# Per-token RMS scales for the attention layer's raw value projections: taken from the broadcast rstd row on the vector engine, with the prologue's wait and copy order rearranged

A Trainium2 kernel in raw Bass, reviewed for correctness before it was run.

## The reference

~~~python
import math
import jax, jax.numpy as jnp
from jax import lax
import numpy as np
D_MODEL = 1024
BATCH = 1
SEQ = 512
DEPTH = 2
N_MIXERS = 2
EXPAND = 2
D_INNER = EXPAND * D_MODEL
EPS = 1e-6
HG_DK = 128
HG_HEADS = D_INNER // HG_DK
HG_DV = D_INNER // HG_HEADS
HG_CHUNK = 32
ATT_HEAD_DIM = 128
ATT_HEADS = D_INNER // ATT_HEAD_DIM
DILATED_GROUPS = ((128, 1), (512, 4), (2048, 16))
N_GROUPS = len(DILATED_GROUPS)
ATT_BLOCK = 128
N_BUCKETS = 32
MAX_DISTANCE = 2048
N_A = (DEPTH + 1) // 2
N_B = DEPTH // 2
ATT_IN_COLS = (3 * N_GROUPS + 1) * D_INNER
HG_IN_COLS = 4 * D_INNER
kernel_name = "hgrn2_dilated_swa_interleaved_hybrid"
def rmsnorm(x, g):
    xf = x.astype(jnp.float32)
    y = xf * lax.rsqrt(jnp.mean(xf * xf, axis=-1, keepdims=True) + EPS)
    return (y * g.astype(jnp.float32)).astype(x.dtype)
def proj_cols(u, w, start, width):
    return u @ w[:, start:start + width]
def hgrn2_mixer(u, w_in, lb, norm_g, w_out):
    B, S, _ = u.shape
    W = D_INNER
    q = proj_cols(u, w_in, 0, W)
    f_pre = proj_cols(u, w_in, W, W)
    i_in = proj_cols(u, w_in, 2 * W, W)
    gate = proj_cols(u, w_in, 3 * W, W)
    f = lb + (1.0 - lb) * jax.nn.sigmoid(f_pre.astype(jnp.float32))
    log_f = jnp.log(f)
    k = 1.0 - f
    n_chunks = S // HG_CHUNK
    def chunks(t):
        t = t.astype(jnp.float32).reshape(B, n_chunks, HG_CHUNK, HG_HEADS, -1)
        return t.transpose(1, 0, 3, 2, 4)
    causal = jnp.tril(jnp.ones((HG_CHUNK, HG_CHUNK), dtype=bool))
    def step(state, xs):
        q_c, k_c, lf_c, v_c = xs
        b = jnp.cumsum(lf_c, axis=2)
        b_last = b[:, :, -1:, :]
        q_dec = q_c * jnp.exp(b)
        scores = jnp.einsum('bhcd,bhsd->bhcs', q_dec, k_c * jnp.exp(-b))
        scores = jnp.where(causal, scores, 0.0)
        o = (jnp.einsum('bhcs,bhse->bhce', scores, v_c)
             + jnp.einsum('bhcd,bhde->bhce', q_dec, state))
        state = (jnp.exp(b_last[:, :, 0, :])[..., None] * state
                 + jnp.einsum('bhcd,bhce->bhde', k_c * jnp.exp(b_last - b), v_c))
        return state, o
    s0 = jnp.zeros((B, HG_HEADS, HG_DK, HG_DV), jnp.float32)
    _, o = lax.scan(step, s0, (chunks(q), chunks(k), chunks(log_f), chunks(i_in)))
    o = o.transpose(1, 0, 3, 2, 4).reshape(B, S, HG_HEADS, HG_DV)
    o = o * lax.rsqrt(jnp.mean(o * o, axis=-1, keepdims=True) + EPS)
    o = o.reshape(B, S, D_INNER) * norm_g.astype(jnp.float32)
    y = o * jax.nn.silu(gate.astype(jnp.float32))
    return y.astype(u.dtype) @ w_out
def t5_bucket(dist):
    max_exact = N_BUCKETS // 2
    df = jnp.maximum(dist, 1).astype(jnp.float32)
    large = max_exact + (jnp.log(df / max_exact) / math.log(MAX_DISTANCE / max_exact)
                         * (N_BUCKETS - max_exact)).astype(jnp.int32)
    large = jnp.minimum(large, N_BUCKETS - 1)
    return jnp.where(dist < max_exact, dist, large)
def dilated_group(q, k, v, bias_table, window, dilation):
    B, S, H, E = q.shape
    d = dilation
    L = S // d
    n_blk = -(-L // ATT_BLOCK)
    Lp = n_blk * ATT_BLOCK
    sub_window = window // d
    def by_residue(t):
        t = t.reshape(B, L, d, H, E).transpose(0, 2, 1, 3, 4)
        return jnp.pad(t, ((0, 0), (0, 0), (0, Lp - L), (0, 0), (0, 0)))
    def banded(t):
        t = jnp.pad(t, ((0, 0), (0, 0), (ATT_BLOCK, 0), (0, 0), (0, 0)))
        t = t.reshape(B, d, n_blk + 1, ATT_BLOCK, H, E)
        return jnp.concatenate([t[:, :, :-1], t[:, :, 1:]], axis=3)
    qb = by_residue(q).reshape(B, d, n_blk, ATT_BLOCK, H, E)
    kb = banded(by_residue(k))
    vb = banded(by_residue(v))
    a = jnp.arange(ATT_BLOCK)[:, None]
    c = jnp.arange(2 * ATT_BLOCK)[None, :]
    rel = ATT_BLOCK + a - c
    band = (rel >= 0) & (rel <= sub_window)
    kpos = (jnp.arange(n_blk)[:, None, None] - 1) * ATT_BLOCK + c[None]
    mask = band[None] & (kpos >= 0)
    bucket = t5_bucket(jnp.maximum(rel, 0) * d)
    bias = bias_table[bucket].astype(jnp.float32).transpose(2, 0, 1)
    s = jnp.einsum('brnqhe,brnkhe->brnhqk', qb, kb,
                   preferred_element_type=jnp.float32) * (E ** -0.5) + bias
    s = jnp.where(mask[None, None, :, None], s, -1e30)
    m = jnp.max(s, axis=-1, keepdims=True)
    p = jnp.exp(s - m)
    den = jnp.sum(p, axis=-1)
    o = jnp.einsum('brnhqk,brnkhe->brnqhe', p, vb.astype(jnp.float32))
    o = o / den.transpose(0, 1, 2, 4, 3)[..., None]
    lse = (m[..., 0] + jnp.log(den)).transpose(0, 1, 2, 4, 3)
    o = o.reshape(B, d, Lp, H, E)[:, :, :L].transpose(0, 2, 1, 3, 4).reshape(B, S, H, E)
    lse = lse.reshape(B, d, Lp, H)[:, :, :L].transpose(0, 2, 1, 3).reshape(B, S, H)
    return o, lse
def dilated_attention_mixer(u, w_in, rel_bias, w_out):
    B, S, _ = u.shape
    W = D_INNER
    outs, lses = [], []
    for g, (window, dilation) in enumerate(DILATED_GROUPS):
        base = 3 * g * W
        q = proj_cols(u, w_in, base, W).reshape(B, S, ATT_HEADS, ATT_HEAD_DIM)
        k = proj_cols(u, w_in, base + W, W).reshape(B, S, ATT_HEADS, ATT_HEAD_DIM)
        v = proj_cols(u, w_in, base + 2 * W, W).reshape(B, S, ATT_HEADS, ATT_HEAD_DIM)
        table = rel_bias[:, g * ATT_HEADS:(g + 1) * ATT_HEADS]
        o, lse = dilated_group(q, k, v, table, window, dilation)
        outs.append(o)
        lses.append(lse)
    wts = jax.nn.softmax(jnp.stack(lses, axis=0), axis=0)
    o = jnp.einsum('gbsh,gbshe->bshe', wts, jnp.stack(outs, axis=0)).reshape(B, S, W)
    gate = proj_cols(u, w_in, 3 * N_GROUPS * W, W)
    y = o * jax.nn.silu(gate.astype(jnp.float32))
    return y.astype(u.dtype) @ w_out
def setup_inputs(seed: int = 0) -> dict:
    key = jax.random.key(seed)
    ks = jax.random.split(key, 10)
    f32 = jnp.float32
    x = jax.random.normal(ks[0], (BATCH, SEQ, D_MODEL), f32)
    ln_g = 1.0 + 0.02 * jax.random.normal(ks[1], (DEPTH, D_MODEL), f32)
    hg_w_in = jax.random.normal(ks[2], (N_A, D_MODEL, HG_IN_COLS), f32) * D_MODEL ** -0.5
    hg_lb_logits = 0.1 * jax.random.normal(ks[3], (DEPTH + 1, D_INNER), f32)
    hg_norm_g = 1.0 + 0.02 * jax.random.normal(ks[4], (N_A, D_INNER), f32)
    hg_w_out = jax.random.normal(ks[5], (N_A, D_INNER, D_MODEL), f32) * D_INNER ** -0.5
    att_w_in = jax.random.normal(ks[6], (N_B, D_MODEL, ATT_IN_COLS), f32) * D_MODEL ** -0.5
    att_w_out = jax.random.normal(ks[7], (N_B, D_INNER, D_MODEL), f32) * D_INNER ** -0.5
    rel_bias = 0.2 * jax.random.normal(ks[8], (N_BUCKETS, N_GROUPS * ATT_HEADS), f32)
    final_g = 1.0 + 0.02 * jax.random.normal(ks[9], (D_MODEL,), f32)
    return {"x": x, "ln_g": ln_g, "hg_w_in": hg_w_in, "hg_lb_logits": hg_lb_logits,
            "hg_norm_g": hg_norm_g, "hg_w_out": hg_w_out, "att_w_in": att_w_in,
            "att_w_out": att_w_out, "rel_bias": rel_bias, "final_g": final_g}
def reference(x, ln_g, hg_w_in, hg_lb_logits, hg_norm_g, hg_w_out, att_w_in, att_w_out,
              rel_bias, final_g):
    lower_bounds = jnp.cumsum(jax.nn.softmax(hg_lb_logits.astype(jnp.float32), axis=0), axis=0)
    h = x
    for i in range(DEPTH):
        u = rmsnorm(h, ln_g[i])
        j = i // N_MIXERS
        if i % N_MIXERS == 0:
            y = hgrn2_mixer(u, hg_w_in[j], lower_bounds[i], hg_norm_g[j], hg_w_out[j])
        else:
            y = dilated_attention_mixer(u, att_w_in[j], rel_bias, att_w_out[j])
        h = h + y.astype(h.dtype)
    return rmsnorm(h, final_g)
_drawn_inputs = setup_inputs
def setup_inputs(seed=0):
    import zlib
    import numpy as np
    out = dict(_drawn_inputs(seed))
    spreads = {}
    factors = {}
    for name, (base, spread) in spreads.items():
        noise = np.random.default_rng([zlib.crc32(name.encode()), seed]).standard_normal(out[name].shape)
        drawn = base * np.exp(spread * noise) if base else spread * noise
        out[name] = __import__('jax').numpy.asarray(drawn.astype(out[name].dtype))
    for name, factor in factors.items():
        out[name] = (out[name] * factor).astype(out[name].dtype)
    return out
~~~

## The kernel before

This version passed the check below.

Parts that the change does not touch are left out, as marked.

~~~python
from contextlib import ExitStack
import numpy as np
import concourse.bass as bass
from concourse import mybir
F32 = mybir.dt.float32
F32R = mybir.dt.float32r
ALU = mybir.AluOpType
ACT = mybir.ActivationFunctionType
AX = mybir.AxisListType
ds = bass.ds
P = 128
S = 512
D = 1024
W = 2048
KT = D // P
H = W // P
HQ = 4
NQ = H // HQ
ST = S // P
CH = 32
NC = P // CH
GROUPS = 3
RES = 4
BUCKETS = 32
EPS = 1e-6
QSCALE = float(P) ** -0.5
MASKED = -1e30
LN_MAX = 2.0 ** 63
SLOTS = 4
TW = 1024
BANKS = 3
EXT = 384
class Layer:
# ... lines 34 to 44 left out
    def tile(self, q, n):
# ... lines 46 to 48 left out
        return off + first, first % SLOTS, turn + first // SLOTS
    def event(self, q, n):
        first = self.event0 + n + (0 if q is None else self.pro)
        off = 0 if q is None else q * self.EV
# ... lines 53 to 65 left out
HG = Layer(0, 0, 0, 3, 1)
AT = Layer(HG.tiles, HG.events, 3 * NQ * HG.groups, 7, GROUPS)
HG_COLS = (1 * W, 0 * W, 3 * W)
AT_COLS = (0, W, 3 * W, 4 * W, 6 * W, 7 * W, 9 * W)
HG_VALUE = (2 * W,)
AT_VALUE = (2 * W, 5 * W, 8 * W)
F_, Q_, G_ = 0, 1, 2
Q0, K0, Q1, K1, Q2, K2, GA = range(7)
LINKS_HG = 4 * 5
LINKS_AT = 4 * 7
TILES = [(0, 0)] + [(b, c) for b in range(1, ST) for c in (b - 1, b)] + [(r, g) for r in range(RES) for g in (1, 2)]
NATURAL = 2 * ST - 1
BATCHES = [range(i, min(i + 4, len(TILES))) for i in range(0, len(TILES), 4)]
def program(nc, x, ln_g, hg_w_in, hg_lb, hg_norm, hg_w_out, at_w_in, at_w_out, rel_bias, final_g,
            consts, onehot, relmask, out):
    ctx = ExitStack()
    with ctx:
        def sb(name, shape, dt=F32):
            return ctx.enter_context(nc.sbuf_tensor(name, shape, dt))
        def sem(name):
            return ctx.enter_context(nc.semaphore(name))
# ... lines 87 to 90 left out
        ext_dram = nc.dram_tensor("ext_rows", [GROUPS, H, EXT], F32, kind="Internal").ap()
        bias_dram = nc.dram_tensor("bias_tiles", [H, P, 4 * P], F32, kind="Internal").ap()
        nat_dram = nc.dram_tensor("natural_stats", [2, S], F32, kind="Internal").ap()
        res_dram = nc.dram_tensor("residue_stats", [2, S], F32, kind="Internal").ap()
# ... lines 95 to 150 left out
        proj = [ctx.enter_context(nc.psum_tensor(f"proj{i}", [P, S], F32)) for i in range(BANKS)]
        inner = [ctx.enter_context(nc.psum_tensor(f"inner{i}", [P, S], F32)) for i in range(5)]
        p_sc, p_kT, p_U, p_O, p_ss = inner
        p_S = inner[0:2]
        p_T = (inner[2], inner[4])
        x_loaded = [sem(f"x_loaded{i}") for i in range(ST)]
        const_loaded = [sem(f"const_loaded{i}") for i in range(8)]
        loaded = [sem(f"loaded{i}") for i in range(SLOTS)]
        bank_free = [sem(f"bank_free{i}") for i in range(BANKS)]
        def sems(names):
            return [sem(n) for n in names.split()]
        ones_ready, ones_r_ready, eps_ready, x_T, x_copied = sems("ones_ready ones_r_ready eps_ready x_T x_copied")
        x_squared, x_rstd_step, x_rstd, diag_ready, rstd_spread = sems("x_squared x_rstd_step x_rstd diag_ready rstd_spread")
        param_T, param_ready, lb_step, lb_exp = sems("param_T param_ready lb_step lb_exp")
        ext_done, ext_ready, ext_stored, bias_stored = sems("ext_done ext_ready ext_stored bias_stored")
        sp_met, pool_met = sems("sp_met pool_met")
        hi_ready, w_ready, value_tile_done, proj_done = sems("hi_ready w_ready value_tile_done proj_done")
        raw_hi_ready, raw_ready = sems("raw_hi_ready raw_ready")
        sq_ready, sq_added, token_sums, feature_sums = sems("sq_ready sq_added token_sums feature_sums")
        rcol_step, rcol_ready, rstd_step = sems("rcol_step rcol_ready rstd_step")
        rstd_ready, u_made, u_hi_ready, u_ready = sems("rstd_ready u_made u_hi_ready u_ready")
        link_hg, link_at = sems("link_hg link_at")
        sigf_bounded, sigf_step, sigf_ready = sems("sigf_bounded sigf_step sigf_ready")
        sigma_bounded, sigma_step, sigma_ready = sems("sigma_bounded sigma_step sigma_ready")
        f_ready, lnf_ready, b_ready, eb_ready = sems("f_ready lnf_ready b_ready eb_ready")
        q_ready, keys_ready, scores_done, sT_ready = sems("q_ready keys_ready scores_done sT_ready")
        kend_ready = sem("kend_ready")
        kT_done, kT_ready, U_done, state_ready = sems("kT_done kT_ready U_done state_ready")
        squared, osq_hi_ready, osq_ready = sems("squared osq_hi_ready osq_ready")
        osum_done, orstd_step, orstd_ready = sems("osum_done orstd_step orstd_ready")
        O_done, y_made, y_hi_ready, y_ready = sems("O_done y_made y_hi_ready y_ready")
        nat_done, res_done, nat_logits = sems("nat_done res_done nat_logits")
        res_logits, nat_probs, res_probs, bias_used = sems("res_logits nat_probs res_probs bias_used")
        stat_a, stat_b, merge_in, merge_exp = sems("stat_a stat_b merge_in merge_exp")
        scaled, T_done, T_even, T_odd = sems("scaled T_done T_even T_odd")
        fin_T, fin_base, fin_sq, fin_step, fin_rstd, fin_ready = sems("fin_T fin_base fin_sq fin_step fin_rstd fin_ready")
        bias_loaded = [sem("bias_n_loaded"), sem("bias_r_loaded")]
        out_stored = [sem(f"out_stored{i}") for i in range(2 * ST)]
# ... lines 189 to 197 left out
        def wait_emptied(eng, layer, q, e):
            _, bank, before = layer.event(q, e)
            eng.wait_ge(bank_free[bank], before + 1)
        def wait_tile_done(eng, layer, q, n, last):
            if q is None:
# ... lines 203 to 211 left out
            else:
                eng.wait_ge(proj_done, layer.event(q, e)[0] + 1)
        def value_bank(layer, q, e):
            first = 0 if q is None else layer.heads
# ... lines 216 to 224 left out
        FIRST_HALVES = ST * KT // 2
# ... lines 226 to 229 left out
        def _(sp):
# ... lines 231 to 240 left out
            def load_after(layer, q, n, last):
                number, slot, _ = layer.tile(q, n)
# ... lines 243 to 259 left out
            load_x(0)
            sp.dma_start(ident[:, :], consts[:, 0:P]).then_inc(const_loaded[0], 16)
            for t in range(1, ST):
                load_x(t)
# ... lines 264 to 284 left out
            sp.wait_ge(O_done, 2 * H)
            sp.dma_start(fg_bc, final_g.rearrange("(a d) -> a d", a=1).broadcast_to([P, D])).then_inc(const_loaded[0], 16)
            for i in range(2 * ST):
                sp.wait_ge(fin_ready, i + 1)
# ... lines 289 to 294 left out
        def _(pool):
            nc.gpsimd.memset(ones[:, :], 1.0).then_inc(ones_ready, 1)
            def load_bias(g):
                pool.dma_start(bias_n[:, :], bias_dram[ds(g, 1), :, 0:2 * P].rearrange("a p n -> p (a n)"))\
# ... lines 299 to 317 left out
        def _(pe):
# ... lines 319 to 324 left out
            def head_tile(layer, q, n, half):
                number, slot, _ = layer.tile(q, n)
                _, bank, before = layer.event(q, n)
                if half == 0:
                    pe.wait_ge(w_ready, number + 1)
                    pe.wait_ge(bank_free[bank], before)
                for k in range(half * KT // 2, (half + 1) * KT // 2):
                    ins = split_matmuls(proj[bank], lambda a: w[a][:, slot, k * P:(k + 1) * P],
# ... lines 333 to 335 left out
            def values(layer, q, group, s, half):
# ... lines 337 to 339 left out
                if half == 0 and psum is proj[bank]:
                    pe.wait_ge(bank_free[bank], before)
                for i in range(2 * half, 2 * half + 2):
                    number, slot, _ = layer.tile(q, first + i)
                    if s == 0:
                        pe.wait_ge(w_ready, number + 1)
                    for k in (2 * i, 2 * i + 1):
                        if q is None and s == 0:
                            pe.wait_ge(u_ready, KT + k + 1)
                        cols = slice(s, S, RES) if group else slice(s * P, (s + 1) * P)
                        ins = split_matmuls(psum, lambda a: u[a][:, k, cols],
                                            lambda b: w[b][:, slot, (k % 2) * S:(k % 2 + 1) * S], k == 0, k == KT - 1)
                    if i == 3:
                        ins.then_inc(proj_done, 1)
                    elif s == ST - 1:
                        ins.then_inc(value_tile_done, 1)
            def value_step(layer, group, k, s):
                number, slot, _ = layer.tile(None, 4 * group + k // 2)
                e = 4 * group + s
                _, bank, before = layer.event(None, e)
                if k % 2 == 0 and s == 0:
                    pe.wait_ge(w_ready, number + 1)
                if s == 0 and layer is HG:
                    pe.wait_ge(u_ready, k + 1)
                elif s == 0 and group == 0:
                    pe.wait_ge(raw_ready, k + 1)
                if k == 0 and layer is AT and value_bank(layer, None, e) is proj[bank]:
                    pe.wait_ge(bank_free[bank], before)
                cols = slice(s, S, RES) if group else slice(s * P, (s + 1) * P)
                ins = split_matmuls(value_bank(layer, None, e), lambda a: u[a][:, k, cols],
                                    lambda b: w[b][:, slot, (k % 2) * S:(k % 2 + 1) * S], k == 0, k == KT - 1)
                if k == KT - 1:
                    ins.then_inc(proj_done, 1)
                elif k % 2 and s == ST - 1:
                    ins.then_inc(value_tile_done, 1)
            def token_sum():
                pe.wait_ge(sq_added, KT - 1)
                for i in range(2 * ST):
                    tokens = slice(i * P, (i + 1) * P) if i < ST else slice(i - ST, S, RES)
                    ins = nc.tensor.matmul(p_ss[:, i:i + 1], sq_sum[:, tokens], ones[:, 0:1], start=True, stop=True)
                ins.then_inc(token_sums, 1)
            def feature_sum():
                pe.wait_ge(rcol_step, 1)
                nc.tensor.matmul(p_ss[:, :], ones[:, :], sq_sum[:, :], start=True, stop=True).then_inc(feature_sums, 1)
            def bias_rows():
                pe.wait_ge(const_loaded[5], 16)
                pe.wait_ge(const_loaded[7], 16)
                for g in range(GROUPS):
                    nc.tensor.matmul(inner[1 + g][0:H, 0:EXT], relb_sb[:, g * H:(g + 1) * H],
                                     onehot_sb[:, g * EXT:(g + 1) * EXT], start=True, stop=True).then_inc(ext_done, 1)
            def out_column(layer, q, tile, event, c, heads):
                number, slot, _ = layer.tile(q, tile)
                _, bank, before = layer.event(q, event)
                pe.wait_ge(w_ready, number + 1)
                pe.wait_ge(bank_free[bank], before)
                for k in heads:
                    if c == 0:
                        pe.wait_ge(y_ready, (0 if layer is HG else H) + head(q, k) + 1)
# ... lines 398 to 409 left out
            def final_transpose(t, k):
                nc.tensor.transpose(final_bank(t, k // 4)[:, (k % 4) * P:(k % 4 + 1) * P],
                                    hT[:, k, t * P:(t + 1) * P], ident[:, :]).then_inc(fin_T, 1)
            def out_projection(layer, q, last):
                tile = layer.heads + (0 if last else layer.pro)
# ... lines 415 to 423 left out
            for i in range(ST * KT):
# ... lines 425 to 429 left out
                nc.tensor.transpose(inner[(i // 4) % 4][:, (i % 4) * P:(i % 4 + 1) * P],
                                    nat[t][:, k // 4, (k % 4) * P:(k % 4 + 1) * P], ident[:, :]).then_inc(x_T, 1)
            for i in (1, 2, 3):
                pe.wait_ge(const_loaded[i], 16)
            nc.tensor.transpose(proj[0][:, 0:80], prow[0:80, 0:P], ident[0:80, 0:80]).then_inc(param_T, 1)
            pe.wait_ge(diag_ready, 1)
            nc.tensor.matmul(p_ss[:, :], ones[:, :], y_f[:, :], start=True, stop=True).then_inc(rstd_spread, 1)
            pe.wait_ge(param_ready, 1)
            for k in range(KT):
# ... lines 439 to 474 left out
            def norm_sum(g):
                pe.wait_ge(osq_ready, g + 1)
                nc.tensor.matmul(p_ss[:, :], ones_r[:, :], osq["hi"], start=True, stop=False)
                nc.tensor.matmul(p_ss[:, :], ones_r[:, :], osq["lo"], start=False, stop=True).then_inc(osum_done, 1)
            def recurrence(g, h, half):
                if half == 0:
# ... lines 481 to 487 left out
            def hg_body(q, last):
                for h in range(HQ):
                    for half in range(2 * HG.per_head):
                        head_tile(HG, q, HG.per_head * h + half // 2, half % 2)
                        if h:
                            recurrence(head(q, h - 1), h - 1, half)
                for half in range(KT):
                    if last:
                        out_column(HG, q, HG.heads + half // 2, HG.heads + half, half, range(HQ - 1))
                    else:
                        values(HG, q, 0, half // 2, half % 2)
                    recurrence(head(q, HQ - 1), HQ - 1, half)
                out_projection(HG, q, last)
            quads(pe, hg_body)
            for k in range(KT):
                if k == KT - 2:
                    token_sum()
                if k == KT - 1:
                    feature_sum()
                for s in range(ST):
                    if k or s >= 2:
                        value_step(AT, 0, k, s)
            for k in range(KT):
                for s in range(ST):
                    value_step(AT, 1, k, s)
            for s in range(ST):
                for half in range(2):
                    values(AT, None, 2, s, half)
            def natural_logits(q, h):
                wait_emptied(pe, AT, q, 7 * h + K0)
                for b in range(ST):
                    lo = max(b - 1, 0) * P
                    n = (b + 1) * P - lo
                    bank = p_S[b // 2]
                    at = (b % 2) * 2 * P
                    ins = nc.tensor.matmul(bank[:, at:at + n], qk[:, 0, b * P:(b + 1) * P], qk[:, 1, lo:lo + n],
                                           start=True, stop=True)
                    if b % 2:
# ... lines 526 to 594 left out
        def _(act):
            def split_hi(layer, q, n, last):
                number, slot, use = layer.tile(q, n)
# ... lines 598 to 601 left out
                nc.scalar.activation(w["hi"][:, slot, :], raw[:, slot, :], ACT.Copy).then_inc(hi_ready, 1)
            def copy_values(layer, q, group, e):
                _, bank, _ = layer.event(q, e)
                number = layer.event(q, e)[0]
# ... lines 606 to 608 left out
                nc.scalar.activation(v_sb[group][:, s, :], value_bank(layer, q, e)[:, :], ACT.Copy,
                                     scale=cols[:, 8 + ST * group + s:9 + ST * group + s] if raw_u else 1.0)\
                    .then_inc(bank_free[bank], 1)
            def u_high(which, k):
                if which:
                    wait_tile_done(act, AT, None, 4 + k // 2, False)
                act.wait_ge(u_made, which * KT + k + 1)
                nc.scalar.activation(u["hi"][:, k, :], tmp[:, k % 2, :], ACT.Copy).then_inc(u_hi_ready, 1)
# ... lines 617 to 620 left out
            def square_column(k):
                if k >= 3:
                    act.wait_ge(sq_added, k - 2)
                nc.scalar.activation(tmp[:, k % 2, :] if k else sq_sum[:, :], hT[:, k, :], ACT.Square).then_inc(sq_ready, 1)
            def first_hi(n):
                act.wait_ge(loaded[n], 16)
                nc.scalar.activation(w["hi"][:, n, :], raw[:, n, :], ACT.Copy).then_inc(hi_ready, 1)
            nc.scalar.preload_act_table_set("natural_log_exp_and_others")
            for t in range(ST):
                act.wait_ge(x_loaded[t], 16)
                nc.scalar.activation(spare[t], nat[t], ACT.Square, accum_out=cols[:, t:t + 1]).then_inc(x_squared, 1)
            act.wait_ge(eps_ready, 1)
            act.wait_ge(x_squared, ST)
            nc.scalar.activation(cols[:, 4:8], cols[:, 0:4], ACT.Ln, scale=1.0 / D, bias=eps[:, :]).then_inc(x_rstd_step, 1)
            act.wait_ge(x_rstd_step, 1)
            nc.scalar.activation(cols[:, 8:12], cols[:, 4:8], ACT.Exp, scale=-0.5).then_inc(x_rstd, 1)
            first_hi(0)
            act.wait_ge(rstd_spread, 1)
            nc.scalar.activation(rstd[:, :], p_ss[:, :], ACT.Copy).then_inc(rstd_ready, 1)
            for k in range(KT):
                u_high(0, k)
                if k % 2 and k < KT - 1:
                    first_hi(k // 2 + 1)
            act.wait_ge(lb_step, 3)
            nc.scalar.activation(param[:, 0:3 * H], param[:, 0:3 * H], ACT.Exp).then_inc(lb_exp, 1)
            def first_value_events(layer, group):
                for i in range(3):
                    if group:
                        u_high(1, 2 * i)
                        u_high(1, 2 * i + 1)
                    split_hi(layer, None, 4 * group + i, False)
                for s in range(ST):
                    copy_values(layer, None, group, 4 * group + s)
                if group:
                    u_high(1, KT - 2)
                    u_high(1, KT - 1)
                split_hi(layer, None, 4 * group + 3, False)
            def value_events(layer, q, group, first):
                base = 4 * group + (0 if q is None else layer.heads)
                for s in range(first, ST):
                    if s == ST - 1:
                        for i in range(3):
                            split_hi(layer, q, base + i, False)
                    copy_values(layer, q, group, base + s)
                split_hi(layer, q, base + 3, False)
            act.wait_ge(ones_ready, 1)
            nc.scalar.activation(ones_r[:, :], ones[:, :], ACT.Copy).then_inc(ones_r_ready, 1)
            first_value_events(HG, 0)
            def kT_copy(g):
                act.wait_ge(kT_done, g + 1)
                nc.scalar.activation(kT[:, :, :].rearrange("p a b -> p (a b)"), p_kT[:, 0:(ST - 1) * P], ACT.Copy)\
                    .then_inc(kT_ready, 1)
            def square(g):
                act.wait_ge(O_done, g + 1)
                nc.scalar.activation(enb[:, :], p_O[:, :], ACT.Square).then_inc(squared, 1)
                act.wait_ge(squared, g + 1)
                nc.scalar.activation(osq["hi"], enb[:, :], ACT.Copy).then_inc(osq_hi_ready, 1)
            def out_rstd(g):
                act.wait_ge(osum_done, g + 1)
                nc.scalar.activation(rstd[:, :], p_ss[:, :], ACT.Ln, scale=1.0 / P, bias=eps[:, :]).then_inc(orstd_step, 1)
                act.wait_ge(orstd_step, g + 1)
                nc.scalar.activation(rstd[:, :], rstd[:, :], ACT.Exp, scale=-0.5).then_inc(orstd_ready, 1)
            def y_high(g, slot):
                act.wait_ge(y_made, g + 1)
                nc.scalar.activation(y["hi"][:, slot, :], y_f[:, :], ACT.Copy).then_inc(y_hi_ready, 1)
            def sigmoid(g):
                act.wait_ge(sigma_bounded, g + 1)
                nc.scalar.activation(eg[:, :], eg[:, :], ACT.Ln, bias=ones[:, 0:1]).then_inc(sigma_step, 1)
                act.wait_ge(sigma_step, 2 * g + 2)
                nc.scalar.activation(eg[:, :], eg[:, :], ACT.Exp, scale=-1.0).then_inc(sigma_ready, 1)
            def hg_body(q, last):
                for h in range(HQ):
# ... lines 693 to 696 left out
                    act.wait_ge(proj_done, number + 1)
                    nc.scalar.activation(ef[:, :], proj[bank][:, :], ACT.Exp, scale=-1.0).then_inc(bank_free[bank], 1)
                    act.wait_ge(sigf_bounded, g + 1)
                    nc.scalar.activation(ef[:, :], ef[:, :], ACT.Ln, bias=ones[:, 0:1]).then_inc(sigf_step, 1)
                    act.wait_ge(sigf_step, g + 1)
                    nc.scalar.activation(ef[:, :], ef[:, :], ACT.Exp, scale=-1.0).then_inc(sigf_ready, 1)
                    split_hi(HG, q, 3 * h + F_, last)
                    act.wait_ge(f_ready, g + 1)
                    nc.scalar.activation(lnf[:, :], fg[:, :], ACT.Ln).then_inc(lnf_ready, 1)
                    if h:
                        square(before)
                    act.wait_ge(b_ready, g + 1)
                    nc.scalar.activation(eb[:, :], bb[:, :], ACT.Exp).then_inc(eb_ready, 1)
                    if h:
                        out_rstd(before)
                    nc.scalar.activation(enb[:, :], bb[:, :], ACT.Exp, scale=-1.0).then_inc(eb_ready, 1)
                    split_hi(HG, q, 3 * h + Q_, last)
                    if h:
                        y_high(before, h - 1)
                    number, bank, _ = HG.event(q, 3 * h + G_)
                    act.wait_ge(proj_done, number + 1)
                    nc.scalar.activation(eg[:, :], proj[bank][:, :], ACT.Exp, scale=-1.0).then_inc(sigma_step, 1)
                    split_hi(HG, q, 3 * h + G_, last)
                    sigmoid(g)
# ... lines 721 to 723 left out
                if not last:
                    copy_values(HG, q, 0, HG.heads)
                    copy_values(HG, q, 0, HG.heads + 1)
                out_rstd(g)
                y_high(g, HQ - 1)
                if not last:
                    value_events(HG, q, 0, 2)
                for i in range(4):
                    if last:
                        raw_high(2 * i)
                        split_hi(HG, q, HG.quad_tiles(last) - 4 + i, last)
                        raw_high(2 * i + 1)
                        square_column(2 * i)
                        square_column(2 * i + 1)
                    else:
                        split_hi(HG, q, HG.quad_tiles(last) - 4 + i, last)
            quads(act, hg_body)
            act.wait_ge(token_sums, 1)
            nc.scalar.activation(cols[:, 0:2 * ST], p_ss[:, 0:2 * ST], ACT.Ln, scale=1.0 / D, bias=eps[:, :])\
                .then_inc(rcol_step, 1)
            act.wait_ge(rcol_step, 1)
            nc.scalar.activation(cols[:, 8:8 + 2 * ST], cols[:, 0:2 * ST], ACT.Exp, scale=-0.5).then_inc(rcol_ready, 1)
            act.wait_ge(feature_sums, 1)
            nc.scalar.activation(rstd[:, :], p_ss[:, :], ACT.Ln, scale=1.0 / D, bias=eps[:, :]).then_inc(rstd_step, 1)
            act.wait_ge(rstd_step, 1)
            nc.scalar.activation(rstd[:, :], rstd[:, :], ACT.Exp, scale=-0.5).then_inc(rstd_ready, 1)
            act.wait_ge(rcol_ready, 1)
            first_value_events(AT, 0)
            first_value_events(AT, 1)
            value_events(AT, None, 2, 0)
            def exps(g, first, logits, signal):
                act.wait_ge(logits, g + 1)
                for b in range(ST):
                    i = first + b
                    n = P if i == 0 else 2 * P
                    nc.scalar.activation(probs[:, i, 0:n], probs[:, i, 0:n], ACT.Exp, bias=negm[:, i:i + 1],
                                         accum_out=stat[:, i // ST, 1, b:b + 1]).then_inc(signal, 1)
            natural = [d.rearrange("k (b p) -> p (k b)", p=P) for d in (nat_dram, res_dram)]
            residue = [d.rearrange("k (i r) -> i k r", r=RES) for d in (nat_dram, res_dram)]
            def store_natural(g):
                act.wait_ge(nat_probs, 4 * g + 4)
                act.dma_start(natural[0], stat[:, 0, :, :].rearrange("p k b -> p (k b)"),
                              allow_slow_non_contiguous=True).then_inc(stat_a, 16)
            def load_natural(g):
                act.wait_ge(stat_a, 32 * g + 16)
# ... lines 769 to 772 left out
            def load_residue(g):
                act.wait_ge(stat_b, 32 * g + 16)
                act.dma_start(stat_o[:, 0, :, :].rearrange("p k b -> p (k b)"), natural[1],
                              allow_slow_non_contiguous=True).then_inc(stat_b, 16)
            def merge_exps(g):
                act.wait_ge(merge_in, g + 1)
                nc.scalar.activation(merge[:, :, :, :], both[:, :, :, :], ACT.Exp).then_inc(merge_exp, 1)
            def copy_odd(g):
                for n, b in enumerate((1, 3)):
# ... lines 782 to 785 left out
            def at_body(q, last):
                for h in range(HQ):
                    g, before = head(q, h), head(q, h - 1) if h else None
                    for i in range(7):
# ... lines 790 to 805 left out
                        if i == GA:
                            nc.scalar.activation(eg[:, :], proj[bank][:, :], ACT.Exp, scale=-1.0).then_inc(sigma_step, 1)
                            if last and h == HQ - 1:
                                store_residue(g)
# ... lines 810 to 812 left out
                        else:
# ... lines 814 to 817 left out
                            nc.scalar.activation(o, src, ACT.Copy, scale=QSCALE if i in (Q0, Q1, Q2) else 1.0)\
                                .then_inc(bank_free[bank], 1)
                            split_hi(AT, q, 7 * h + i, last)
                        if i == K1:
# ... lines 822 to 844 left out
            for t in range(ST):
                nc.scalar.activation(raw[:, t, 0:S], final_bank(t, 0)[:, :], ACT.Square,
                                     accum_out=cols[:, t:t + 1]).then_inc(fin_sq, 1)
            act.wait_ge(fin_base, 1)
            for t in range(ST):
                act.wait_ge(fin_T, second_half(t))
                nc.scalar.activation(raw[:, t, S:2 * S], final_bank(t, 1)[:, :], ACT.Square,
                                     accum_out=cols[:, 4 + t:5 + t]).then_inc(fin_sq, 1)
                act.wait_ge(fin_sq, ST + t + 1)
                nc.scalar.activation(cols[:, 8 + t:9 + t], cols[:, 4 + t:5 + t], ACT.Ln, scale=1.0 / D,
                                     bias=cols[:, t:t + 1]).then_inc(fin_step, 1)
                act.wait_ge(fin_step, t + 1)
                nc.scalar.activation(cols[:, 12 + t:13 + t], cols[:, 8 + t:9 + t], ACT.Exp, scale=-0.5).then_inc(fin_rstd, 1)
        @block.vector
        def _(dve):
            def split_lo(layer, q, n, last):
                if layer is AT and last and n + SLOTS >= layer.quad_tiles(True):
                    return
                number, slot, _ = layer.tile(q, n)
# ... lines 864 to 870 left out
            def norm(which):
                dve.wait_ge(rstd_ready, which + 1)
                for k in range(KT + 1):
                    if k < KT:
                        if k >= 2:
                            dve.wait_ge(u_ready, which * KT + k - 1)
                        nc.vector.scalar_tensor_tensor(out=tmp[:, k % 2, :], in0=hT[:, k, :],
                                                       scalar=param[:, 64 + which * KT + k:65 + which * KT + k],
                                                       in1=rstd[:, :], op0=ALU.mult, op1=ALU.mult).then_inc(u_made, 1)
                    if k:
                        dve.wait_ge(u_hi_ready, which * KT + k)
# ... lines 882 to 893 left out
            def add_squares(k):
                dve.wait_ge(sq_ready, k + 1)
                if k > 1:
                    dve.wait_ge(sq_added, k - 1)
                nc.vector.tensor_tensor(sq_sum[:, :], sq_sum[:, :], tmp[:, k % 2, :], ALU.add).then_inc(sq_added, 1)
            nc.vector.memset(eps[:, :], EPS).then_inc(eps_ready, 1)
            for i in range(2 * ST):
                t, half = i // 2, i % 2
# ... lines 902 to 936 left out
            for g in range(GROUPS):
                dve.wait_ge(ext_done, g + 1)
                nc.vector.tensor_tensor(ext_sb[:, g * EXT:(g + 1) * EXT], inner[1 + g][0:H, 0:EXT],
                                        relmask_sb[:, g * EXT:(g + 1) * EXT], ALU.add).then_inc(ext_ready, 1)
            for n in range(3):
                split_lo(HG, None, n, False)
# ... lines 943 to 946 left out
            split_lo(HG, None, 3, False)
            def gate(layer, q, h, g, event):
                _, bank, _ = layer.event(q, event)
                dve.wait_ge(sigma_ready, g + 1)
                nc.vector.tensor_tensor(sg[:, :], proj[bank][:, :], eg[:, :], ALU.mult).then_inc(bank_free[bank], 1)
            def bound(t, signal):
                nc.vector.tensor_scalar(t[:, :], t[:, :], LN_MAX, None, ALU.min).then_inc(signal, 1)
# ... lines 954 to 982 left out
            def decays(link, q, h, g, low_before):
                number, bank, _ = HG.event(q, 3 * h + Q_)
                chunk = lambda t: t[:, :].rearrange("p (b j c) -> p b j c", b=ST, j=NC)
                A = chunk(eb)[:, :, :, CH - 1:CH]
# ... lines 987 to 989 left out
                qstep = lambda r: qx[:, :, r, r - 1:NC, :]
                nc.vector.tensor_tensor(qstep(1), chunk(proj[bank]), chunk(eb), ALU.mult).then_inc(bank_free[bank], 1)
                nc.vector.reciprocal(undo[:, :, :], A[:, :, :, 0])
                nc.vector.tensor_copy(tail[:, :, 3:4], A[:, :, 3, :])
# ... lines 994 to 1021 left out
            def y_low(g, slot):
                dve.wait_ge(y_hi_ready, g + 1)
                nc.vector.tensor_tensor(y["lo"][:, slot, :], y_f[:, :], y["hi"][:, slot, :].bitcast(F32), ALU.subtract)\
                    .then_inc(y_ready, 1)
            def add_out(layer, q, event, k):
                number, bank, _ = layer.event(q, event)
                dve.wait_ge(proj_done, number + 1)
                nc.vector.tensor_tensor(hT[:, k, :], hT[:, k, :], proj[bank][:, :], ALU.add)\
                    .then_inc(bank_free[bank], 1)
            def out_shares(layer, q, last):
                tile = layer.heads + (0 if last else layer.pro)
# ... lines 1033 to 1066 left out
            def hg_body(q, last):
# ... lines 1068 to 1107 left out
                    add_out(HG, q, HG.heads + 3, 3)
                hg_output(link, g)
                y_low(g, HQ - 1)
                if last:
                    for k in range(4, KT):
                        add_out(HG, q, HG.heads + k, k)
                else:
                    for n in range(4):
                        split_lo(HG, q, HG.heads + n, last)
                if last:
                    last_shares(q)
                else:
                    out_shares(HG, q, last)
                assert links == LINKS_HG, links
            quads(dve, hg_body)
            for n in range(4):
                split_lo(AT, None, n, False)
            norm(1)
            for n in range(8, AT.pro):
                split_lo(AT, None, n, False)
            def biases(g, first, tile, done, loaded_, banks, signal, link):
                dve.wait_ge(loaded_, 16 * g + 16)
                for i in range(2):
                    dve.wait_ge(done, 2 * g + i + 1)
                    if first == 0 and i == 0:
                        nc.vector.tensor_tensor(probs[:, 0, 0:P], banks[0][:, 0:P], tile[:, P:2 * P], ALU.add)
                        ins = nc.vector.tensor_tensor(probs[:, 1, :], banks[0][:, 2 * P:4 * P], tile, ALU.add)
                    else:
                        ins = nc.vector.tensor_tensor(probs[:, first + 2 * i:first + 2 * i + 2, :],
                                                      banks[i][:, :].rearrange("p (a b) -> p a b", a=2),
                                                      tile.unsqueeze(1).broadcast_to([P, 2, 2 * P]), ALU.add)
                ins.then_inc(bias_used, 1)
                dve.wait_ge(bias_used, 2 * g + (2 if first else 1))
                if first == 0:
                    nc.vector.tensor_reduce(stat[:, 0, 0, 0:1], probs[:, 0, 0:P], AX.X, ALU.max)
                    link(nc.vector.tensor_reduce(stat[:, 0, 0, 1:ST], probs[:, 1:ST, :], AX.X, ALU.max))
                else:
                    link(nc.vector.tensor_reduce(stat[:, 1, 0, :], probs[:, ST:2 * ST, :], AX.X, ALU.max))
# ... lines 1146 to 1171 left out
            def at_output(g):
                dve.wait_ge(O_done, H + g + 1)
                nc.vector.tensor_tensor(y_f[:, :], p_O[:, :], sg[:, :], ALU.mult).then_inc(y_made, 1)
            def at_body(q, last):
                links = 0
# ... lines 1177 to 1232 left out
            dve.wait_ge(fin_sq, ST)
            nc.vector.tensor_scalar(cols[:, 0:ST], cols[:, 0:ST], 1.0 / D, EPS, ALU.mult, ALU.add).then_inc(fin_base, 1)
            for t in range(ST):
                dve.wait_ge(fin_rstd, t + 1)
# ... lines 1237 to 1262 left out
def kernel(**inputs):
# ... lines 1264 to 1274 left out
    args = [nc.dram_tensor(n, v.shape, F32, kind="ExternalInput").ap() for n, v in arrays.items()]
    out = nc.dram_tensor("out", (S, D), F32, kind="ExternalOutput").ap()
# ... lines 1277 to 1280 left out
~~~

## The change

The attention prologue projects the value groups 0 and 1 from the un-normalised residual and scales them per token when they are evacuated. The change drops the eight small PE matmuls and the extra ScalarE Ln/Exp pair that produced those per-token scales. DVE now multiplies the broadcast `rstd` row by the identity and reduces, which gives `cols[:, 8:16]` in both natural and residue order. Weight splits for tiles 4 to 6 move ahead of the rstd work, and PE's wait on a `proj` bank no longer counts group-0 events that live in `inner`, so group 1 can follow group 0 without waiting for its copies.

~~~diff
--- before.py
+++ after.py
@@ -165,9 +165,9 @@
         ext_done, ext_ready, ext_stored, bias_stored = sems("ext_done ext_ready ext_stored bias_stored")
         sp_met, pool_met = sems("sp_met pool_met")
         hi_ready, w_ready, value_tile_done, proj_done = sems("hi_ready w_ready value_tile_done proj_done")
         raw_hi_ready, raw_ready = sems("raw_hi_ready raw_ready")
-        sq_ready, sq_added, token_sums, feature_sums = sems("sq_ready sq_added token_sums feature_sums")
+        sq_ready, sq_added, feature_sums = sems("sq_ready sq_added feature_sums")
         rcol_step, rcol_ready, rstd_step = sems("rcol_step rcol_ready rstd_step")
         rstd_ready, u_made, u_hi_ready, u_ready = sems("rstd_ready u_made u_hi_ready u_ready")
         link_hg, link_at = sems("link_hg link_at")
         sigf_bounded, sigf_step, sigf_ready = sems("sigf_bounded sigf_step sigf_ready")
@@ -363,24 +363,19 @@
                     pe.wait_ge(u_ready, k + 1)
                 elif s == 0 and group == 0:
                     pe.wait_ge(raw_ready, k + 1)
                 if k == 0 and layer is AT and value_bank(layer, None, e) is proj[bank]:
-                    pe.wait_ge(bank_free[bank], before)
+                    in_inner = sum(layer.event(None, i)[1] == bank for i in range(ST))
+                    pe.wait_ge(bank_free[bank], before - in_inner)
                 cols = slice(s, S, RES) if group else slice(s * P, (s + 1) * P)
                 ins = split_matmuls(value_bank(layer, None, e), lambda a: u[a][:, k, cols],
                                     lambda b: w[b][:, slot, (k % 2) * S:(k % 2 + 1) * S], k == 0, k == KT - 1)
                 if k == KT - 1:
                     ins.then_inc(proj_done, 1)
                 elif k % 2 and s == ST - 1:
                     ins.then_inc(value_tile_done, 1)
-            def token_sum():
+            def feature_sum():
                 pe.wait_ge(sq_added, KT - 1)
-                for i in range(2 * ST):
-                    tokens = slice(i * P, (i + 1) * P) if i < ST else slice(i - ST, S, RES)
-                    ins = nc.tensor.matmul(p_ss[:, i:i + 1], sq_sum[:, tokens], ones[:, 0:1], start=True, stop=True)
-                ins.then_inc(token_sums, 1)
-            def feature_sum():
-                pe.wait_ge(rcol_step, 1)
                 nc.tensor.matmul(p_ss[:, :], ones[:, :], sq_sum[:, :], start=True, stop=True).then_inc(feature_sums, 1)
             def bias_rows():
                 pe.wait_ge(const_loaded[5], 16)
                 pe.wait_ge(const_loaded[7], 16)
@@ -499,10 +494,8 @@
                     recurrence(head(q, HQ - 1), HQ - 1, half)
                 out_projection(HG, q, last)
             quads(pe, hg_body)
             for k in range(KT):
-                if k == KT - 2:
-                    token_sum()
                 if k == KT - 1:
                     feature_sum()
                 for s in range(ST):
                     if k or s >= 2:
@@ -642,20 +635,27 @@
                 if k % 2 and k < KT - 1:
                     first_hi(k // 2 + 1)
             act.wait_ge(lb_step, 3)
             nc.scalar.activation(param[:, 0:3 * H], param[:, 0:3 * H], ACT.Exp).then_inc(lb_exp, 1)
-            def first_value_events(layer, group):
+            def first_value_events(layer):
                 for i in range(3):
-                    if group:
-                        u_high(1, 2 * i)
-                        u_high(1, 2 * i + 1)
-                    split_hi(layer, None, 4 * group + i, False)
+                    split_hi(layer, None, i, False)
                 for s in range(ST):
-                    copy_values(layer, None, group, 4 * group + s)
-                if group:
-                    u_high(1, KT - 2)
-                    u_high(1, KT - 1)
-                split_hi(layer, None, 4 * group + 3, False)
+                    copy_values(layer, None, 0, s)
+                split_hi(layer, None, 3, False)
+            def raw_value_events():
+                for i in range(ST):
+                    if i == ST - 1:
+                        for s in range(ST):
+                            copy_values(AT, None, 1, ST + s)
+                    u_high(1, 2 * i)
+                    u_high(1, 2 * i + 1)
+                    split_hi(AT, None, 4 + i, False)
+                    if i == 0:
+                        act.wait_ge(rcol_ready, 1)
+                    if i < 2:
+                        copy_values(AT, None, 0, 2 * i)
+                        copy_values(AT, None, 0, 2 * i + 1)
             def value_events(layer, q, group, first):
                 base = 4 * group + (0 if q is None else layer.heads)
                 for s in range(first, ST):
                     if s == ST - 1:
@@ -664,9 +664,9 @@
                     copy_values(layer, q, group, base + s)
                 split_hi(layer, q, base + 3, False)
             act.wait_ge(ones_ready, 1)
             nc.scalar.activation(ones_r[:, :], ones[:, :], ACT.Copy).then_inc(ones_r_ready, 1)
-            first_value_events(HG, 0)
+            first_value_events(HG)
             def kT_copy(g):
                 act.wait_ge(kT_done, g + 1)
                 nc.scalar.activation(kT[:, :, :].rearrange("p a b -> p (a b)"), p_kT[:, 0:(ST - 1) * P], ACT.Copy)\
                     .then_inc(kT_ready, 1)
@@ -737,20 +737,16 @@
                         square_column(2 * i + 1)
                     else:
                         split_hi(HG, q, HG.quad_tiles(last) - 4 + i, last)
             quads(act, hg_body)
-            act.wait_ge(token_sums, 1)
-            nc.scalar.activation(cols[:, 0:2 * ST], p_ss[:, 0:2 * ST], ACT.Ln, scale=1.0 / D, bias=eps[:, :])\
-                .then_inc(rcol_step, 1)
-            act.wait_ge(rcol_step, 1)
-            nc.scalar.activation(cols[:, 8:8 + 2 * ST], cols[:, 0:2 * ST], ACT.Exp, scale=-0.5).then_inc(rcol_ready, 1)
+            for n in range(3):
+                split_hi(AT, None, n, False)
             act.wait_ge(feature_sums, 1)
             nc.scalar.activation(rstd[:, :], p_ss[:, :], ACT.Ln, scale=1.0 / D, bias=eps[:, :]).then_inc(rstd_step, 1)
             act.wait_ge(rstd_step, 1)
             nc.scalar.activation(rstd[:, :], rstd[:, :], ACT.Exp, scale=-0.5).then_inc(rstd_ready, 1)
-            act.wait_ge(rcol_ready, 1)
-            first_value_events(AT, 0)
-            first_value_events(AT, 1)
+            split_hi(AT, None, 3, False)
+            raw_value_events()
             value_events(AT, None, 2, 0)
             def exps(g, first, logits, signal):
                 act.wait_ge(logits, g + 1)
                 for b in range(ST):
@@ -1119,10 +1115,22 @@
                 else:
                     out_shares(HG, q, last)
                 assert links == LINKS_HG, links
             quads(dve, hg_body)
-            for n in range(4):
+            for n in range(3):
                 split_lo(AT, None, n, False)
+            dve.wait_ge(rstd_ready, 2)
+            picked = (y_f, eg)
+            for i, row in enumerate((rstd[:, :].rearrange("p (t n) -> p t n", t=ST),
+                                     rstd[:, :].rearrange("p (n r) -> p r n", r=RES))):
+                nc.vector.tensor_tensor(picked[i][:, :].rearrange("p (t n) -> p t n", t=ST), row,
+                                        ident[:, :].unsqueeze(1).broadcast_to([P, ST, P]), ALU.mult).then_inc(rcol_step, 1)
+            for i in range(2):
+                dve.wait_ge(rcol_step, i + 1)
+                ins = nc.vector.tensor_reduce(cols[:, 8 + ST * i:8 + ST * (i + 1)],
+                                              picked[i][:, :].rearrange("p (t n) -> p t n", t=ST), AX.X, ALU.add)
+            ins.then_inc(rcol_ready, 1)
+            split_lo(AT, None, 3, False)
             norm(1)
             for n in range(8, AT.pro):
                 split_lo(AT, None, n, False)
             def biases(g, first, tile, done, loaded_, banks, signal, link):
~~~

## The check

The check is the build for the chip, then a run in the instruction-level simulator with its race detector on. The run must end, and the outputs must be finite and agree with the reference within bounds. The ways it can end:

A. it passes
B. a data race: two accesses to the same memory (SBUF, PSUM or DRAM) that nothing orders, a PSUM bank conflict among them
C. a semaphore race: a wait that different increments can meet, or an increment or clear that is not ordered with a wait and can change what the wait sees
D. deadlock or hang: instructions wait on each other for ever, whether the build finds the cycle, the simulator stops, or the run times out
E. NaN or inf turns up in an output or on the way
F. wrong values: finite, but they differ from the reference by more than the check allows
G. a read of memory that was never written or still holds another tile's data, or an access out of bounds
H. the build refuses the kernel: no space, an operand or instruction that the hardware rules do not allow, or a check of the builder such as low-precision accumulation
I. the chip stops the program with an error

## The review, before the run

**PSUM banks across the group 0 / group 1 boundary (highest risk).** There are eight banks, three `proj` and five `inner`, with `p_ss = inner[4]`.
- Both groups run with k outside and s inside, so each holds four live accumulators.
- Group 0 cannot be in `p_ss`, because `feature_sum` overwrites all of it before k = 7. With `in_inner` counting all four of its events, group 0 sits in `inner[0..3]`.
- Group 1 has events 4 to 7 over three rotating banks. Event 7 repeats event 4's bank, so it cannot be in `proj`; it must be in an `inner` bank. The body of `value_bank` is not shown, but only `p_ss` is left unless a live group-0 bank is taken.

**What orders PE's first group-1 write to that bank after ACT's `activation(rstd[:, :], p_ss[:, :], ACT.Ln, ...)`?**
- Before the change, s = 0..2 waited for the full `before` on `bank_free`. That covered the copies of events 1, 2, and 0 and 3. ACT issues those after the Ln, so `p_ss` was protected by implication.
- Now the waits are `before - in_inner`. Let base be the number of events on a bank before the AT layer. Event 4 waits base+1−1, event 5 base+1−1, event 6 base+2−2. All three are met by HG releases alone.
- s = 3 has no bank wait, since the `is proj[bank]` condition is false.
- `w_ready` for tile 4 comes from `split_hi(AT, None, 0)` and `split_lo(AT, None, 0)`. Both now precede the `feature_sums` and `rstd_ready` waits. Tiles 5 and 6 are the same. Only tile 7 (k = 6) follows rstd.
- `raw_ready` is waited only for group 0. PE never waits on `rstd_step`.

So PE's k = 0, s = 3 matmul into `p_ss` and ACT's read of `p_ss` have no happens-before edge. In time, PE has the four k = 7 steps and three group-1 steps in between, so the values would probably be right. A detector that follows semaphores still sees an unordered read and write of one bank. The Trainium skill's PSUM page says that TensorE writing a bank while ScalarE reads it there is a collision, which hardware does not arbitrate. If event 7 used one of `inner[0..3]` instead, it would be worse: the group-0 copies come after `u_high(1, 0)`, which waits for group 1's tile 4.

**Deadlock.** ACT waits for tile 4 in `u_high(1, 0)` before it copies group 0. PE can finish tile 4 because of the reduced waits. DVE reaches `norm(1)` after `split_lo(AT, None, 3)`, whose hi half ACT makes before `raw_value_events`. The relative order of `u_high` and `split_hi` is unchanged. No cycle found.

**Semaphores.** `rcol_step` gets two DVE increments, waited as 1 then 2. `rcol_ready` is raised once by the last reduce, and the first reduce precedes it on the same engine. Group-0 `bank_free` increments follow `rcol_ready`, which follows DVE's HG `add_out` increments, so the reduced waits are not ambiguous. Group 2's full waits still hold.

**Scratch reuse.** `y_f` was last read by ACT before `y_hi_ready`, which DVE waited for in `y_low`. `eg` was last used by `gate` on DVE. ACT's next `eg` write follows its `rcol_ready` wait. `rstd` is rewritten only after `feature_sums`, which depends on DVE's `sq_added`, behind the last `hg_output`. Safe.

**The earlier side of p_ss.** `feature_sum` waits for `sq_added`, which follows the last `out_rstd` through DVE. Safe.

**Layout and numerics.** Diagonal picking gives `rstd[t*128+p]` and `rstd[4p+r]`, matching the token slices and the scale index `8+ST*group+s`. All operands are fp32, and the broadcast and reduce forms already occur in `biases`. No uninitialised read found.

Least trust: the `before - in_inner` wait, which removed the only edge protecting `p_ss` at group 1, s = 3.

A 14%, B 76%, C 3%, D 3%, E 0.5%, F 1.5%, G 1%, H 0.5%, I 0.5%.
Forecast: B.

## The result

The version failed with a data race.

~~~text
PsumBankConflict: PSUM bank conflict (core 0): PE WRITE(inner4) and the earlier Activation READ(inner4) both use PSUM bank 7, partitions 0-31, and nothing orders them: the earlier instruction is Activation instruction #377 and engine PE is only synchronized with Activation instructions through #374. Two engines may not access one 2048-byte PSUM bank within the same 32-partition quadrant at the same time, reads included and whether or not their bytes overlap (here partitions 0-127 on Activation and 0-127 on PE): the bank is one single-ported RAM per partition and the hardware does not arbitrate. On trn2 the NEFF runs to completion and NRT reports TRAINIUM_NC_ERROR_TYPE_PSUM_COLLISION (NRT_EXEC_COMPLETED_WITH_ERR, code 1004), a colliding read can return corrupted data and a colliding Activation or DVE write is mostly dropped; measured for every pairing of a PE write, an Activation read or write and a DVE read or write in one block, clean across quadrants and across banks. Order the two with a semaphore wait, or put them on different banks. (neuron-cc's scheduler fences such pairs, in a pass concourse does not run; Tile serializes the accesses to each PSUM bank.)
Prior Instruction I-6067 : ACT Activation wait:S[feature_sums]>=1 out=[dt.float32@rstd_set:[[512, 128], [1, 512]]] in=[dt.float32@inner4_set:[[512, 128], [1, 512]], dt.float32@eps_set:[[1, 128], [1, 1]], 0.0009765625, 0] func=ActivationFunctionType.Ln  update:S[rstd_step]++1
Current Instruction I-2656 :  PE Matmult out=[dt.float32@inner4_set:[[512, 128], [1, 512]]] in=[dt.float32r@w_hi_set:[[4096, 128], [1, 512]], dt.float32r@u_hi_set+3:[[4096, 128], [4, 128]]] start_tensor_calc=True stop_tensor_calc=False tile_size=(128, 128) tile_position=(0, 0) 
~~~

## The repair

A later version passed the same check. Against the failing version:

~~~diff
--- before.py
+++ after.py
@@ -360,18 +360,20 @@
                 if k % 2 == 0 and s == 0:
                     pe.wait_ge(w_ready, number + 1)
                 if s == 0 and layer is HG:
                     pe.wait_ge(u_ready, k + 1)
                 elif s == 0 and group == 0:
                     pe.wait_ge(raw_ready, k + 1)
                 if k == 0 and layer is AT and value_bank(layer, None, e) is proj[bank]:
                     in_inner = sum(layer.event(None, i)[1] == bank for i in range(ST))
                     pe.wait_ge(bank_free[bank], before - in_inner)
+                elif k == 0 and layer is AT and group:
+                    pe.wait_ge(rstd_step, 1)
                 cols = slice(s, S, RES) if group else slice(s * P, (s + 1) * P)
                 ins = split_matmuls(value_bank(layer, None, e), lambda a: u[a][:, k, cols],
                                     lambda b: w[b][:, slot, (k % 2) * S:(k % 2 + 1) * S], k == 0, k == KT - 1)
                 if k == KT - 1:
                     ins.then_inc(proj_done, 1)
                 elif k % 2 and s == ST - 1:
                     ins.then_inc(value_tile_done, 1)
             def feature_sum():
                 pe.wait_ge(sq_added, KT - 1)
~~~

## Why

**The instructions in the message.** The PE matmul writes `inner4`, reads `u_hi_set+3` with a column step of 4, and has start set and stop clear. That fits `cols = slice(s, S, RES) if group` with s = 3 and k = 0, called from `value_step(AT, 1, k, s)`. It is the first write of the fourth accumulator of group 1. The earlier instruction is the Ln of `nc.scalar.activation(rstd[:, :], p_ss[:, :], ACT.Ln, scale=1.0 / D, bias=eps[:, :])`. `p_ss` is the last of `inner`, so it is `inner4`.

**What ordered the pair before.** Two indirect edges did, and neither named `p_ss`.
- PE waited for the full `before` in `pe.wait_ge(bank_free[bank], before)` at group 1, s = 0..2. That count includes the group-0 copies, which ACT issued after the Ln.
- PE's `w_ready` wait for tile 4 depended on `split_hi(AT, None, 0)`. ACT reached it inside `first_value_events(AT, 0)`, also after the Ln.

**How the change lost both.**
- `pe.wait_ge(bank_free[bank], before - in_inner)` takes off the group-0 events. With three rotating banks, events 4, 5 and 6 lose 1, 1 and 2, so HG releases alone satisfy them.
- `for n in range(3): split_hi(AT, None, n, False)` now stands before `act.wait_ge(feature_sums, 1)`. The split of tile 4 therefore no longer implies the Ln.

Event 7 (s = 3) has no wait of its own, because `value_bank(...) is proj[bank]` is false there. The message says PE is synchronized with Activation through #374 and that the Ln is #377. Three split instructions precede the Ln in code order. If waits are not numbered separately, #374 is the split of tile 4, PE's latest source of order from ACT.

**The race in order.** PE issues `feature_sum()` into `p_ss`. It then runs the four k = 7 steps of group 0 and three steps of group 1. Then it writes `p_ss` again with start set. ACT reads `p_ss` after `feature_sums`, and before that second write PE waits for nothing that follows that read.

**The repair.** Both added lines matter, and nothing else changed. `elif k == 0 and layer is AT and group:` catches the group-1 event that is not in `proj`. `pe.wait_ge(rstd_step, 1)` waits for the increment carried by the Ln itself. The following Exp works in `rstd`, not in PSUM, so the Ln is the right instruction to wait for. This is a cure: the read has completed before the bank is overwritten.

It adds no cycle. `feature_sum()` stands earlier in PE's order than the new wait, and the Ln needs `feature_sums` from it. The `and group` part is needed. Group 0's k = 0 steps run before `feature_sum()`, so a wait there would stop PE before it issued what the Ln waits for (not run).

**Not settled.** No run shows whether the write and the read would overlap in time, or whether `rstd` would come out wrong. Neither edge was put back alone, so it is not run whether either would have been enough.

## On a chip

It could do harm on a chip if the two instructions overlap: the Trainium skill's page "PSUM — Partial Sum Buffer" and the tool message both say a PE write and an Activation read of one bank and quadrant are not arbitrated, raise `PSUM_COLLISION` (1004) and can return wrong data. If PE arrived first, the start matmul would replace the sums before the Ln read them, so `rstd` and the token scales taken from it would be wrong. Whether the timing would bring either about is not shown.

## The review in hindsight

The review named the fault exactly: PE's k = 0, s = 3 matmul of group 1 into `p_ss` against ACT's Ln, with no semaphore between them. The step that decided it was to go through every wait PE still had. It found that `before - in_inner` is met by HG releases, that s = 3 has no bank wait, and that `w_ready` for tile 4 now comes from a split placed ahead of `feature_sums`. It also placed event 7 in `p_ss` by elimination, with the body of `value_bank` not printed, and the message confirms it.

One real flaw is the closing line, which says the reduced wait "removed the only edge protecting `p_ss`". There had been a second. In the old code `split_hi(AT, None, 0)` was called in `first_value_events(AT, 0)`, after the Ln, so `w_ready` for tile 4 also carried the order. The review says these splits "now precede" the `feature_sums` wait, which the Ln follows, but does not count the move as half of the loss. By the code, a reader who relaxed only the bank wait would have kept that edge.

## What to carry to other kernels

When a wait is relaxed or a producer is moved earlier, list everything the old order implied, including buffers the wait never names. Here a bank-release count and a weight-ready count both kept a PSUM bank safe, and the change weakened both. For each PSUM bank that is written again, find the last access by each other engine and ask for a wait that follows that access's own completion. Distance in program order on the writing engine is not such a wait.
